# A change to a kernel

A Trainium2 kernel in raw Bass. Each change is traced through the code before it is run; then its result is given, and at the end why.

## The inputs

From the reference program:

~~~python
D_MODEL = 1024
BATCH = 1
SEQ = 512
DEPTH = 1
N_META = 16
D_MIX = D_MODEL
GLA_WIDTH = D_MIX // 2
GLA_HEADS = 4
GLA_DV = GLA_WIDTH // GLA_HEADS
GLA_DK = GLA_DV // 2
GLA_KEY_WIDTH = GLA_HEADS * GLA_DK
GLA_GATE_RANK = 16
GLA_TAU = 16.0
GLA_CHUNK = 64
SWA_WIDTH = D_MIX - GLA_WIDTH
SWA_HEAD_DIM = 64
SWA_Q_HEADS = SWA_WIDTH // SWA_HEAD_DIM
SWA_KV_HEADS = 2
SWA_GROUP = SWA_Q_HEADS // SWA_KV_HEADS
SWA_KV_WIDTH = SWA_KV_HEADS * SWA_HEAD_DIM
WINDOW = 128
SWA_BLOCK = 128
ROPE_THETA = 10000.0
D_FF = 256 * ((8 * D_MODEL // 3 + 255) // 256)
NORM_EPS = 1e-6
NEG_INF = -1e30
IN_SPLITS = (GLA_KEY_WIDTH, GLA_KEY_WIDTH, GLA_WIDTH, GLA_WIDTH, GLA_GATE_RANK,
             SWA_WIDTH, SWA_KV_WIDTH, SWA_KV_WIDTH)
D_IN = sum(IN_SPLITS)
kernel_name = "hybrid_gla_swa_macaron_layer"
_drawn_inputs = setup_inputs
def setup_inputs(seed: int = 0) -> dict:
    key = jax.random.key(seed)
    ks = jax.random.split(key, 24)
    f32 = jnp.float32
    nrm = lambda k, shape, s: jax.random.normal(k, shape, f32) * s
    gain = lambda k, shape: 1.0 + 0.05 * jax.random.normal(k, shape, f32)
    Dp = DEPTH
    return {
        "x": jax.random.normal(ks[0], (BATCH, SEQ, D_MODEL), f32),
        "meta_tokens": nrm(ks[1], (N_META, D_MODEL), 1.0),
        "ffn1_pre_norm": gain(ks[2], (Dp, D_MODEL)),
        "ffn1_w_gate": nrm(ks[3], (Dp, D_MODEL, D_FF), D_MODEL ** -0.5),
        "ffn1_w_up": nrm(ks[4], (Dp, D_MODEL, D_FF), D_MODEL ** -0.5),
        "ffn1_w_down": nrm(ks[5], (Dp, D_FF, D_MODEL), D_FF ** -0.5),
        "ffn1_post_norm": gain(ks[6], (Dp, D_MODEL)),
        "mix_pre_norm": gain(ks[7], (Dp, D_MODEL)),
        "w_in": nrm(ks[8], (Dp, D_MODEL, D_IN), D_MODEL ** -0.5),
        "gla_w_a2": nrm(ks[9], (Dp, GLA_GATE_RANK, GLA_KEY_WIDTH), GLA_GATE_RANK ** -0.5),
        "gla_b_a": nrm(ks[10], (Dp, GLA_KEY_WIDTH), 0.1),
        "gla_out_norm": gain(ks[11], (Dp, GLA_DV)),
        "swa_sinks": nrm(ks[12], (Dp, SWA_Q_HEADS), 0.5),
        "swa_out_norm": gain(ks[13], (Dp, SWA_WIDTH)),
        "w_out": nrm(ks[14], (Dp, D_MIX, D_MODEL), D_MIX ** -0.5),
        "mix_post_norm": gain(ks[15], (Dp, D_MODEL)),
        "ffn2_pre_norm": gain(ks[16], (Dp, D_MODEL)),
        "ffn2_w_gate": nrm(ks[17], (Dp, D_MODEL, D_FF), D_MODEL ** -0.5),
        "ffn2_w_up": nrm(ks[18], (Dp, D_MODEL, D_FF), D_MODEL ** -0.5),
        "ffn2_w_down": nrm(ks[19], (Dp, D_FF, D_MODEL), D_FF ** -0.5),
        "ffn2_post_norm": gain(ks[20], (Dp, D_MODEL)),
    }
def setup_inputs(seed=0):
    import zlib
    import numpy as np
    out = dict(_drawn_inputs(seed))
    spreads = {}
    factors = {'gla_b_a': 3.452,
     'gla_out_norm': 2.949,
     'swa_sinks': 8.0,
     'ffn2_post_norm': 3.731,
     'swa_out_norm': 2.675}
    for name, (base, spread) in spreads.items():
        noise = np.random.default_rng([zlib.crc32(name.encode()), seed]).standard_normal(out[name].shape)
        drawn = base * np.exp(spread * noise) if base else spread * noise
        out[name] = __import__('jax').numpy.asarray(drawn.astype(out[name].dtype))
    for name, factor in factors.items():
        out[name] = (out[name] * factor).astype(out[name].dtype)
    return out
~~~

## The kernel

This version passes the check below. Parts that the changes do not touch are left out, as marked.

~~~python
from contextlib import ExitStack
import numpy as np
import concourse.bass as bass
from concourse import mybir
F32 = mybir.dt.float32
F32R = mybir.dt.float32r
U32 = mybir.dt.uint32
ALU = mybir.AluOpType
ACT = mybir.ActivationFunctionType
AX_X = mybir.AxisListType.X
P = 128
D_MODEL = 1024
SEQ = 512
N_META = 16
L = SEQ + N_META
D_FF = 2816
EPS = 1e-6
KD = D_MODEL // P
KF = D_FF // P
KH = KF // 2
GLA_HEADS, GLA_DK, GLA_DV, GATE_RANK = 4, 64, 128, 16
GLA_TAU = 16.0
SWA_HEADS, KV_HEADS, HEAD_DIM = 8, 2, 64
GROUP = SWA_HEADS // KV_HEADS
ROPE_THETA = 10000.0
NEG = -1e30
C = 128
NC = SEQ // C
SPAN = N_META + 2 * C
LEVELS = [64, 32, 16, 8, 4, 2, 1]
T_GA, T_GK, T_GQ, T_SV, T_SK, T_SQ, T_GV, T_GG = 0, 1, 3, 5, 6, 7, 11, 15
N_IN = 19
UP_UNITS, DOWN_UNITS = 2 * KF, 2 * KD
U_UP1 = 0
U_DOWN1 = U_UP1 + UP_UNITS
U_IN = U_DOWN1 + DOWN_UNITS
U_OUT = U_IN + N_IN
U_UP2 = U_OUT + KD
U_DOWN2 = U_UP2 + UP_UNITS
N_UNITS = U_DOWN2 + DOWN_UNITS
RAW, OPS = 4, 2
W_UP, W_DOWN = KD * P, KH * P
V_PRE1, V_POST1, V_PREM, V_POSTM, V_PRE2, V_POST2 = (KD * n for n in range(6))
V_SWA = 6 * KD
V_GLA = V_SWA + 4
V_BA = V_GLA + 1
V_SINK = V_BA + 2
V_EPS = V_SINK + SWA_HEADS
N_VEC = V_EPS + 2
N_PRE1, N_POST1, N_PREM, N_SWA, N_GLA, N_POSTM, N_PRE2, N_POST2 = 0, 1, 3, 4, 5, 6, 8, 9
BEFORE = {N_PRE1: 0, N_PREM: 1, N_PRE2: 3}
POST = {N_POST1: 0, N_POSTM: 1, N_POST2: 2}
HALVED = [1, 2, 1]
BLOCKS = 4
LEAD_LAG, SUM_STEP, SPREAD_STEP = (KD, KD - 2), 3, 5
POOL_TILES = (3, 6)
PAIR, PASSES = 2, NC * KV_HEADS * 2
def whole_tiles_before(post):
    return sum(KD - n for n in HALVED[:post])
def halves_before(post):
    return 2 * sum(HALVED[:post])
def norm_copies(norm):
    return norm + 1 - 2 * (norm > N_GLA)
def hybrid_layer(nc, x_t, vecs, up1, down1, w_in, w_a2, w_out, up2, down2, cos_t, sin_t, ident, select, band,
                 level_mask, out):
    ctx = ExitStack()
    with ctx:
        def sb(name, shape, dt, stack=ctx):
            return stack.enter_context(nc.sbuf_tensor(name, shape, dt))
        def sem(name):
            return ctx.enter_context(nc.semaphore(name))
# ... lines 72 to 93 left out
        with ExitStack() as s:
# ... lines 95 to 111 left out
            attn = sb("attn", [P, GLA_HEADS * SEQ], F32, s)
# ... lines 113 to 119 left out
            with ExitStack() as x:
                decay = sb("decay", [P, 2, SEQ], F32, x)
                lv_k = sb("lv_k", [P, 2, 2, SEQ], F32, x)
                lv_q = sb("lv_q", [P, 2, 2, SEQ], F32, x)
            with ExitStack() as x:
                scores = sb("scores", [P, 3, PAIR, SPAN], F32, x)
                p_t = sb("p_t", [P, PAIR, 2, C], F32, x)
                vs_tok = sb("vs_tok", [P, NC + 1, P], F32, x)
                vtok = sb("vtok", [P, NC + 1, 4 * P], F32, x)
        with ExitStack() as s:
            hid2_hi, hid2_lo = sb("hid2_hi", [P, KF, SEQ], F32R, s), sb("hid2_lo", [P, KF, SEQ], F32R, s)
# ... lines 131 to 137 left out
        ps = ctx.enter_context(nc.psum_tensor("ps", [P, 8, 512], F32))
# ... lines 139 to 160 left out
        lv_diff, lv_exp, lv_k_ready, lv_q_ready = sem("lv_diff"), sem("lv_exp"), sem("lv_k_ready"), sem("lv_q_ready")
        lv_scored, lv_taken = sem("lv_scored"), sem("lv_taken")
        turned, turned_out = sem("turned"), sem("turned_out")
        v_taken, swa_summed = sem("v_taken"), sem("swa_summed")
# ... lines 165 to 171 left out
        out_dve, out_pool, stored = sem("out_dve"), sem("out_pool"), sem("stored")
        def f32(ap):
            return ap.bitcast(F32)
        def unit(base, j, i=0):
            return base + j + RAW * i, (base + j) % RAW, (base + j) // RAW + i, (base + j) % OPS
        def in_psum(bank, n_tok):
            return ps[:, bank:bank + 2, 0:L // 2] if n_tok == L else ps[:, bank, 0:SEQ]
        def row(ap, n_tok):
            return ap.rearrange("p (b n) -> p b n", b=2) if n_tok == L else ap[:, 0:SEQ]
        def tokens(n_tok):
            return slice(L - n_tok, L)
        def half_cols(half, n_tok):
            return slice(half * (n_tok // 2), (half + 1) * (n_tok // 2))
        def h_cols(half, n_tok):
            start = L - n_tok + half * (n_tok // 2)
            return slice(start, start + n_tok // 2)
        def pool_tiles_before(k):
            return sum(n < k for n in POOL_TILES)
        def in_bank(j):
            return 2 * j if j < 3 else 2 * ((j - 3) % 2)
        in_dst = [None] * N_IN
        in_dst[T_GA] = proj[:, 15, :]
        in_dst[T_SK], in_dst[T_SV] = kv2[:, 0, :], kv2[:, 1, :]
        for t, at, count in ((T_GK, 0, 2), (T_GQ, 2, 2), (T_GV, 4, 4), (T_SQ, 8, 4), (T_GG, 12, 4)):
            for n in range(count):
                in_dst[t + n] = proj[:, at + n, :]
        ga = proj[0:GATE_RANK, 15, :]
        gk, gq = proj[:, 0:2, :], proj[:, 2:4, N_META:L]
        gv, gg = proj[:, 4:8, :], proj[:, 12:16, N_META:L]
        sk, sv = kv2[:, 0, :], kv2[:, 1, :]
        sq_heads = proj[:, 8:12, N_META:L]
        o_gla = proj[:, 0:4, 0:SEQ]
        o_swa = sq_heads
        z_log_t = attn[:, 0:2 * L].rearrange("p (t n) -> p t n", t=2)
        z_min = k_out[:, :, :]
        state = k_out[:, :, 0:SEQ].rearrange("p t (c n) -> p t c n", c=NC)
        attn_heads = attn[:, :].rearrange("p (h n) -> p h n", h=GLA_HEADS)
        GAP_Z = 2 * 3 + 1
        GAP_B, GAP_DECAY, GAP_LV = GAP_Z + 2, GAP_Z + 3, 2 * 6 + 1
        GAP_TURN = GAP_LV + len(LEVELS) + 1
        GAP_SWA = GAP_TURN + 1
        assert GAP_SWA + PASSES == 2 * N_IN
        FREE = slice(3 * P, 4 * P)
        v_work = {}
        for n in range(4):
            for b in (0, 2):
                v_work[2 * (T_GV + n + 1) + b // 2] = ("blocks", n, b)
        for n in (0, 2):
            v_work[2 * (T_GV + 5) + n // 2] = ("meta", n, 0)
        for c in range(NC):
            v_work[2 * (T_GV + 6) + c] = ("state", c, 0)
        assert min(v_work) >= GAP_SWA and max(v_work) == 2 * N_IN - 1
        def v_done(g):
            return sum(other < g for other in v_work)
        def swa_pass(p):
            return p // (NC * KV_HEADS), (p // KV_HEADS) % NC, p % KV_HEADS
        block = ctx.enter_context(nc.Block())
        @block.sync
        def _(sp):
            def load(src, base, j, width, i=0):
                u, slot, turn, _ = unit(base, j, i)
                if base + j >= RAW:
                    sp.wait_ge(lo_split, u - RAW + 1)
                sp.dma_start(raw[:, slot, 0:width], src[j + RAW * i]).then_inc(raw_landed[slot], 16)
            def stream(src, base, count, width, first=0):
                rounds = (count - first) // RAW
                with sp.Fori(0, rounds) as i:
                    for j in range(RAW):
                        load(src, base, first + j, width, i)
                for j in range(first + RAW * rounds, count):
                    load(src, base, j, width)
# ... lines 243 to 255 left out
            sp.wait_ge(unit_used, U_IN)
            for dst, src in ((cos_s[:, :], cos_t), (sin_s[:, :], sin_t), (wa2_s[:, :], w_a2),
                             (band_s[:, :, :], band), (lmask[:, :, :], level_mask)):
                sp.dma_start(dst, src).then_inc(table_landed, 16)
            stream(w_in, U_IN, N_IN, W_UP, first=4)
            stream(w_out, U_OUT, KD, W_UP)
# ... lines 262 to 273 left out
        def _(pe):
            def k_tile(slot, k, xh, xl, kx_, bank, n_tok, first, last):
                width = L // 2 if n_tok == L else SEQ
                wh, wl = w_hi[:, slot, k * P:(k + 1) * P], w_lo[:, slot, k * P:(k + 1) * P]
                for n in range(n_tok // width):
                    dst, cols = ps[:, bank + n, 0:width], slice(n * width, (n + 1) * width)
                    pe.matmul(dst, wh, xh[:, kx_, cols], start=first, stop=False)
                    pe.matmul(dst, wh, xl[:, kx_, cols], start=False, stop=False)
                    mm = pe.matmul(dst, wl, xh[:, kx_, cols], start=False, stop=last)
                return mm
            def products(base, j, i, xh, xl, k0, nk, bank, n_tok, first=True, last=True, after=None):
                u, _, _, slot = unit(base, j, i)
                pe.wait_ge(lo_split, u + 1)
                for k in range(nk):
                    mm = k_tile(slot, k, xh, xl, k0 + k, bank, n_tok, first and k == 0, last and k == nk - 1)
                    if k == nk - 1:
                        mm.then_inc(unit_used, 1)
                    if after and k in after:
                        after[k]()
            def half_k_tile(slot, k, xh, xl, kx_, dst, half, n_tok, first, last):
                wh, wl = w_hi[:, slot, k * P:(k + 1) * P], w_lo[:, slot, k * P:(k + 1) * P]
                cols = half_cols(half, n_tok)
                pe.matmul(dst, wh, xh[:, kx_, cols], start=first, stop=False)
                pe.matmul(dst, wh, xl[:, kx_, cols], start=False, stop=False)
                return pe.matmul(dst, wl, xh[:, kx_, cols], start=False, stop=last)
            def half_norm_sum(norm, half, n_tok):
                post, w = POST[norm], n_tok // BLOCKS
                pe.wait_ge(half_summed, halves_before(post) + HALVED[post] * (half + 1))
                for b in range(2):
                    at = (2 * half + b) * w
                    mm = pe.matmul(ps[0:2, 4 + 2 * half, 0:w], select_s[:, 15 - b:17 - b], sumsq[:, at:at + w],
                                   start=b == 0, stop=b == 1)
                mm.then_inc(norm_summed, 1)
            def half_spread(norm, half, n_tok):
                pe.wait_ge(norm_ready, norm + half + 1)
                w = n_tok // BLOCKS
                for b in range(2):
                    mm = pe.matmul(ps[:, 5 + 2 * half, b * w:(b + 1) * w], ident_s[0:2, b:b + 1].broadcast_to([2, P]),
                                   stat[0:2, (norm + half) % 2, 0:w], start=True, stop=True)
                mm.then_inc(norm_spread, 1)
# ... lines 314 to 355 left out
            def lead_pair(base, xh, xl, banks, n_tok, ready):
# ... lines 357 to 369 left out
                mm.then_inc(unit_used, 1)
            def block_sums(norm, srcs, n_tok, bank, rows=BLOCKS, row0=0, start=True, stop=True):
                w = n_tok // BLOCKS
                for n, src in enumerate(srcs):
                    for b in range(BLOCKS):
                        at = row0 + b
                        mm = pe.matmul(ps[0:rows, bank, 0:w], select_s[:, 15 - at:15 - at + rows],
                                       src[:, b * w:(b + 1) * w], start=start and n == 0 and b == 0,
                                       stop=stop and n == len(srcs) - 1 and b == BLOCKS - 1)
                if stop:
                    mm.then_inc(norm_summed, 1)
            def spread(norm, n_tok, bank, rows=BLOCKS):
                pe.wait_ge(norm_ready, norm + 1)
                w = n_tok // BLOCKS
                for b in range(rows):
                    if rows > BLOCKS:
                        dst = ps[:, bank + 2 * (b // BLOCKS), (b % BLOCKS) * w:(b % BLOCKS + 1) * w]
                    elif n_tok == L:
                        dst = ps[:, bank + b // 2, (b % 2) * w:(b % 2 + 1) * w]
                    else:
                        dst = ps[:, bank, b * w:(b + 1) * w]
                    mm = pe.matmul(dst, ident_s[0:rows, b:b + 1].broadcast_to([rows, P]), stat[0:rows, norm % 2, 0:w],
                                   start=True, stop=True)
                mm.then_inc(norm_spread, 1)
            def pre_sum(norm, n_tok, bank):
                if norm == N_PRE1:
                    pe.wait_ge(select_landed, 32)
                pe.wait_ge(summed, (KD - 1) * (BEFORE[norm] + (1 if norm == N_PRE1 else 2)))
                block_sums(norm, [sumsq], n_tok, bank)
            def ffn_up(base, tile0, xh, xl, n_tok, norm):
                def tile(t, j, q, i=0):
                    pe.wait_ge(gu_evicted, tile0 + t - 1)
                    products(base, j, i, xh, xl, 0, KD, 4 * q, n_tok)
                    products(base, j + 1, i, xh, xl, 0, KD, 4 * q + 2, n_tok)
# ... lines 404 to 418 left out
                def tile(d, j, q, i=0):
                    if isinstance(d, int) and d == 0:
                        pe.wait_ge(hid_ready, hid0 + KF - 2)
                        pe.wait_ge(gu_evicted, hid0 + KF - 1)
                    else:
                        if not (isinstance(d, int) and tile0 + d < 2):
                            pe.wait_ge(y_evicted, tile0 + d - 1)
                    products(base, j, i, hi, lo, 0, KH, 2 * q, n_tok, last=False)
                    if isinstance(d, int) and d == 0:
                        pe.wait_ge(hid_ready, hid0 + KF)
                    products(base, j + 1, i, hi, lo, KH, KH, 2 * q, n_tok, first=False)
                tile(0, 0, 0)
                tile(1, 2, 1)
                with pe.Fori(1, KD // 2 - 1) as i:
                    tile(2 * i, 0, 0, i)
                    tile(2 * i + 1, 2, 1, i)
                tile(KD - 2, 2 * KD - 4, 0)
                last_pair(base + 2 * KD - 2, norm, hi, lo, KH, (2, 2), n_tok, [tile0 + KD - 2] * 2, 3, 9)
            def gate_logits():
                pe.wait_ge(table_landed, 16 * 5)
                pe.wait_ge(proj_evicted, 3)
                for t in range(2):
                    for n in range(2):
                        mm = pe.matmul(ps[:, 4 + 2 * t + n, 0:L // 2], wa2_s[:, t * P:(t + 1) * P],
                                       ga[:, n * L // 2:(n + 1) * L // 2], start=True, stop=True)
                mm.then_inc(z_done, 1)
            def level_scores(lv):
                diagonal = lv == len(LEVELS)
                if not diagonal:
                    pe.wait_ge(lv_k_ready, lv + 1)
                    pe.wait_ge(lv_q_ready, lv + 1)
                if lv:
                    pe.wait_ge(lv_taken, lv)
                for head in range(GLA_HEADS):
                    rows = slice(64 * (head % 2), 64 * (head % 2) + 64)
                    for c in range(NC):
                        cols = slice(c * C, (c + 1) * C)
                        if diagonal:
                            kl, ql = gk[rows, head // 2, N_META + c * C:N_META + (c + 1) * C], gq[rows, head // 2, cols]
                        else:
                            kl, ql = lv_k[rows, lv % 2, head // 2, cols], lv_q[rows, lv % 2, head // 2, cols]
                        mm = pe.matmul(ps[:, 4 + head, cols], kl, ql, start=True, stop=True)
                mm.then_inc(lv_scored, 1)
            def turn_early():
                pe.wait_ge(lv_taken, len(LEVELS) + 1)
                pe.wait_ge(k_out_ready, 1)
                for b in range(NC):
                    pe.transpose(ps[:, 4, b * P:(b + 1) * P], sv[:, N_META + b * C:N_META + (b + 1) * C], ident_s[:, :])
                pe.transpose(ps[0:N_META, 5, 0:P], sv[:, 0:N_META], ident_s[:, :])
                for c in range(NC - 1):
                    for t in range(2):
                        col = (c % 2) * 2 * P + t * P
                        pe.transpose(ps[:, 6 + c // 2, col:col + P], k_out[:, t, N_META + c * C:N_META + (c + 1) * C],
                                     ident_s[:, :])
                for t in range(2):
                    mm = pe.transpose(ps[0:N_META, 7, (2 + t) * P:(3 + t) * P], k_out[:, t, 0:N_META], ident_s[:, :])
                mm.then_inc(turned, 1)
            def gla_work(kind, n, b):
                if kind == "blocks":
                    pe.wait_ge(proj_evicted, T_GV + n + 1)
                    for i in range(2):
                        at = N_META + (b + i) * C
                        pe.transpose(ps[:, 4 + i, FREE], gv[:, n, at:at + C], ident_s[:, :])
                elif kind == "meta":
                    for i in range(2):
                        pe.transpose(ps[0:N_META, 4 + i, FREE], gv[:, n + i, 0:N_META], ident_s[:, :])
                else:
                    rows = C if n else N_META
                    for head in range(GLA_HEADS):
                        at = 64 * (head % 2)
                        pe.matmul(ps[at:at + 64, 4 + head // 2, FREE], ktok[0:rows, n, head * 64:head * 64 + 64],
                                  vtok[0:rows, n, head * P:(head + 1) * P], start=True, stop=True)
            def swa_scores(p):
                pair, c, g = swa_pass(p)
# ... lines 493 to 495 left out
                else:
                    pe.wait_ge(turned_out, 1)
                    pe.wait_ge(kx_ready, 1 + 2 * NC)
                if v_done(GAP_SWA + p):
                    pe.wait_ge(v_taken, v_done(GAP_SWA + p))
                if GAP_SWA + p in v_work:
                    gla_work(*v_work[GAP_SWA + p])
                for n in range(PAIR):
                    mm = pe.matmul(ps[:, 4 + n, 0:SPAN], sq_heads[rows, PAIR * pair + n, c * C:(c + 1) * C],
                                   kx[rows, c, :], start=True, stop=True)
                mm.then_inc(s_done, 1)
            def swa_turn(p):
# ... lines 508 to 518 left out
            def swa_values(p):
                pair, c, g = swa_pass(p)
                pe.wait_ge(p_taken, p + 1)
                cols = slice(64 * g, 64 * g + 64)
                dst = ps[64 * g:64 * g + 64, 7, PAIR * C:2 * PAIR * C]
                pe.matmul(dst, vs_tok[0:N_META, 0, cols], p_tm[:, :, :], start=True, stop=False)
                if c:
                    pe.matmul(dst, vs_tok[:, c, cols], p_t[:, :, 0, :], start=False, stop=False)
                pe.matmul(dst, vs_tok[:, c + 1, cols], p_t[:, :, 1, :], start=False, stop=True).then_inc(pv_done, 1)
            def gap_first(g):
                if g == 2 * 2:
                    pre_sum(N_PREM, L, 6)
                if g == 2 * 2 + 1:
                    spread(N_PREM, L, 6)
                p = g - GAP_SWA
                if 0 <= p - 3:
                    swa_values(p - 3)
            def gap(g):
                if g == GAP_Z:
                    gate_logits()
                if 0 <= g - GAP_LV <= len(LEVELS):
                    level_scores(g - GAP_LV)
                if g == GAP_TURN:
                    turn_early()
                p = g - GAP_SWA
                if 0 <= p - 2:
                    swa_turn(p - 2)
                if 0 <= p < PASSES:
                    swa_scores(p)
            ffn_up(U_UP1, 0, xa_hi, xa_lo, L, N_PRE1)
            ffn_down(U_DOWN1, 0, 0, hid1_hi, hid1_lo, L, N_POST1)
            lead_halves(U_IN, N_POST1, xb_hi, xb_lo, (in_bank(0), in_bank(1)), L, BEFORE[N_PREM] * KD)
            for j in range(2, N_IN):
                if j == 2:
                    pe.wait_ge(r_ready, norm_copies(N_POST1 + 1))
                elif j < 5:
                    pe.wait_ge(proj_evicted, j - 2)
                else:
                    pe.wait_ge(proj_evicted, j - 1)
                products(U_IN, j, 0, xb_hi, xb_lo, 0, KD, in_bank(j), L, after={
                    1: lambda: gap_first(2 * j), 3: lambda: gap(2 * j),
                    5: lambda: gap_first(2 * j + 1), 7: lambda: gap(2 * j + 1)})
            def gla_output(head):
                rows = slice(64 * (head % 2), 64 * (head % 2) + 64)
                if head == 0:
                    pe.wait_ge(v_taken, len(v_work) - 1)
                    pe.wait_ge(q_in_ready, 1)
                    pe.wait_ge(proj_evicted, N_IN)
                for c in range(NC):
                    cols = slice(c * C, (c + 1) * C)
                    pe.matmul(ps[:, head, cols], vtok[:, c + 1, head * P:(head + 1) * P], attn_heads[:, head, cols],
                              start=True, stop=False)
                    if head == 0 and c == NC - 1:
                        pe.wait_ge(v_taken, len(v_work))
                    mm = pe.matmul(ps[:, head, cols], state[rows, head // 2, c, :], q_in[rows, head // 2, cols],
                                   start=False, stop=True)
                mm.then_inc(og_done, 1)
            gap_first(2 * N_IN)
            gla_output(0)
            gap(2 * N_IN)
            gla_output(1)
            gap_first(2 * N_IN + 1)
            gap(2 * N_IN + 1)
            gla_output(2)
            gap_first(2 * N_IN + 2)
            gla_output(3)
            pe.wait_ge(swa_summed, 1 + 2 * NC)
            block_sums(N_SWA, [swa_sq[:, 0, :]], SEQ, 6)
            for head in range(GLA_HEADS):
                pe.wait_ge(og_squared, head + 1)
                block_sums(N_GLA, [gla_sq[:, head, :]], SEQ, 7, rows=GLA_HEADS * NC, row0=head * NC, start=head == 0,
                           stop=head == GLA_HEADS - 1)
                if head == 1:
                    spread(N_SWA, SEQ, 6)
            def cat_arrived(k):
                if k == 0:
                    pe.wait_ge(og_taken, GLA_HEADS)
                if k == 1:
                    spread(N_GLA, SEQ, 1, rows=GLA_HEADS * NC)
                pe.wait_ge(cat_ready, k + 1)
            def out_tile(t, n):
                pe.wait_ge(y_evicted, KD + t - 1)
                pe.wait_ge(lo_split, U_OUT + t + 1)
                for k in range(KD):
                    mm = k_tile((U_OUT + n) % OPS, k, cat_hi, cat_lo, k, 2 * n, SEQ, k == 0, k == KD - 1)
                mm.then_inc(unit_used, 1)
# ... lines 605 to 614 left out
        def _(act):
            def split_hi(base, j, width, i=0):
                u, raw_slot, turn, slot = unit(base, j, i)
                if base + j >= OPS:
                    act.wait_ge(unit_used, u - OPS + 1)
                act.wait_ge(raw_landed[raw_slot], 16 * (turn + 1))
                act.activation(w_hi[:, slot, 0:width], raw[:, raw_slot, 0:width], ACT.Copy).then_inc(hi_split, 1)
            def root(norm, w, bank, n_feat, rows=BLOCKS, half_step=False):
                act.wait_ge(norm_summed, norm + 1)
                if norm >= 2:
                    act.wait_ge(norm_spread, norm - 1)
                col = V_EPS + half_step
                act.activation(stat[0:rows, norm % 2, 0:w], ps[0:rows, bank, 0:w], ACT.Sqrt,
                               bias=vec[0:rows, col:col + 1], scale=(4.0 if half_step else 1.0) / n_feat).then_inc(rms_ready, 1)
            def preload_sqrt():
                act.activation(small_root[:, :], carry[:, 0:1], ACT.Sqrt).then_inc(act_step, 1)
            def operand_tile(k):
                act.activation(xa_hi[:, k, :], h[:, k, :], ACT.Copy, scale=vec[:, V_PRE1 + k:V_PRE1 + k + 1]).then_inc(x_hi, 1)
                if k >= 3:
                    act.wait_ge(summed, k - 2)
                act.activation(sq[:, k % 2, :] if k else sumsq[:, :], h[:, k, :], ACT.Square).then_inc(squared, 1)
            def half_operand(norm, half, k, n_tok, xh, v0):
                before, turn = pool_tiles_before(k), BEFORE[norm] - 1 + half
                if k in POOL_TILES:
                    act.wait_ge(h_pool, len(POOL_TILES) * turn + before + 1)
                else:
                    act.wait_ge(h_updated, (KD - len(POOL_TILES)) * turn + k - before + 1)
                act.activation(xh[:, k, half_cols(half, n_tok)], h[:, k, h_cols(half, n_tok)], ACT.Copy,
                               scale=vec[:, v0 + k:v0 + k + 1]).then_inc(x_hi, 1)
            def half_square(half, k, n_tok, squares):
                cols = half_cols(half, n_tok)
                act.activation(squares[:, k, cols], h[:, k, h_cols(half, n_tok)], ACT.Square).then_inc(squared, 1)
            def hidden_tile(tile0, t, hi, n_tok):
                act.wait_ge(gate_scaled, tile0 + t + 1)
                act.activation(gate[:, 0:n_tok], gate[:, 0:n_tok], ACT.Silu).then_inc(silu_done, 1)
                act.wait_ge(hid_written, tile0 + t + 1)
                act.activation(hi[:, t, :], up[:, 0:n_tok], ACT.Copy).then_inc(hid_hi, 1)
# ... lines 652 to 676 left out
            def result_tile(d, y, v0, norm, used, n_tok):
                act.wait_ge(unit_used, used)
                if d == 0:
                    act.wait_ge(norm_summed, norm)
                if d >= 3:
                    act.wait_ge(y_summed, whole_tiles_before(POST[norm]) - POST[norm] + d - 2)
                src = in_psum(2 * (d % 2), n_tok)
                act.activation(row(sq[:, d % 2, :] if d else sumsq, n_tok), src, ACT.Square).then_inc(y_squared, 1)
                act.activation(row(y[:, d, :], n_tok), src, ACT.Copy, scale=vec[:, v0 + d:v0 + d + 1]).then_inc(y_evicted, 1)
# ... lines 686 to 700 left out
            def half_root(norm, half, n_tok, half_step):
                root(norm + half, n_tok // BLOCKS, 4 + 2 * half, D_MODEL, rows=2, half_step=half_step)
# ... lines 703 to 721 left out
            def ffn_down(base, y, v0, norm, n_tok):
                preload_sqrt()
                for d in range(KD - 1):
                    split_hi(base, 2 * d + 2, W_DOWN)
                    split_hi(base, 2 * d + 3, W_DOWN)
                    result_tile(d, y, v0, norm, base + 2 * d + 2, n_tok)
            def gate_logs():
                act.wait_ge(z_done, 1)
                for t in range(2):
                    act.activation(row(z_log_t[:, t, :], L), in_psum(4 + 2 * t, L), ACT.Abs,
                                   bias=vec[:, V_BA + t:V_BA + t + 1]).then_inc(z_log, 1)
            def gate_logs_rest():
                act.wait_ge(z_log, 2)
                act.activation(z_log_t, z_log_t, ACT.Exp, scale=-1.0).then_inc(z_log, 1)
                act.wait_ge(z_log, 3)
                act.activation(z_log_t, z_log_t, ACT.Ln, bias=1.0).then_inc(z_log, 1)
            def chunk_decays():
                act.wait_ge(b_ready, 1)
                act.activation(q_in[:, :, :], b_real[:, :, :], ACT.Exp, scale=1 / GLA_TAU).then_inc(q_exp, 1)
                act.activation(dec[:, :, :], b_real[:, :, C - 1:SEQ:C], ACT.Exp, scale=1 / GLA_TAU).then_inc(q_exp, 1)
                act.wait_ge(k_diff, 1)
                act.activation(k_out[:, :, :], k_out[:, :, :], ACT.Exp, scale=1 / GLA_TAU).then_inc(k_exp, 1)
            def level_decays(lv):
                m = LEVELS[lv]
                act.wait_ge(lv_diff, lv + 1)
                d = decay[:, :, :].rearrange("p t (n x) -> p (t n) x", x=2 * m)
                act.activation(d[:, :, 0:m], d[:, :, 0:m], ACT.Exp, scale=-1 / GLA_TAU).then_inc(act_step, 1)
                act.activation(d[:, :, m:2 * m], d[:, :, m:2 * m], ACT.Exp, scale=1 / GLA_TAU).then_inc(lv_exp, 1)
            def take_turned():
                act.wait_ge(turned, 1)
                act.activation(vs_tok[:, 1:NC + 1, :], ps[:, 4, :].rearrange("p (b n) -> p b n", b=NC), ACT.Copy)\
                   .then_inc(act_step, 1)
                act.activation(vs_tok[0:N_META, 0, :], ps[0:N_META, 5, 0:P], ACT.Copy).then_inc(act_step, 1)
                act.activation(ktok[:, 1:NC, :], ps[:, 6:8, :].rearrange("p b (c n) -> p (b c) n", c=2)[:, 0:NC - 1, :],
                               ACT.Copy).then_inc(act_step, 1)
                act.activation(ktok[0:N_META, 0, :], ps[0:N_META, 7, 2 * P:4 * P], ACT.Copy).then_inc(turned_out, 1)
            def swa_out(p):
                pair, c, g = swa_pass(p)
                act.wait_ge(pv_done, p + 1)
                rows, cols = slice(64 * g, 64 * g + 64), slice(c * C, (c + 1) * C)
                src = ps[rows, 7, PAIR * C:2 * PAIR * C].rearrange("p (n t) -> p n t", n=PAIR)
                heads = slice(PAIR * pair, PAIR * pair + PAIR)
                act.activation(swa_sq[rows, heads, cols], src, ACT.Square).then_inc(act_step, 1)
                act.activation(o_swa[rows, heads, cols], src, ACT.Copy).then_inc(pv_evicted, 1)
            def swa_evict(p):
                act.wait_ge(p_turned, p + 1)
                src = ps[:, 6, :].rearrange("p (n b t) -> p n b t", n=PAIR, b=2)
                if swa_pass(p)[1]:
                    act.activation(p_t[:, :, :, :], src, ACT.Copy).then_inc(act_step, 1)
                else:
                    act.activation(p_t[:, :, 1, :], src[:, :, 1, :], ACT.Copy).then_inc(act_step, 1)
                act.activation(p_tm[:, :, :], ps[0:N_META, 7, 0:PAIR * C].rearrange("p (n t) -> p n t", n=PAIR),
                               ACT.Copy).then_inc(p_taken, 1)
            def swa_exp(p):
                act.wait_ge(s_max, p + 1)
                for n in range(PAIR):
                    act.activation(scores[:, p % 3, n, :], scores[:, p % 3, n, :], ACT.Exp,
                                   bias=small[:, p % 3, 0, n:n + 1], accum_out=small[:, p % 3, 1, n:n + 1])\
                       .then_inc(act_step, 1)
                act.activation(small[:, p % 3, 2, :], small[:, p % 3, 2, :], ACT.Exp).then_inc(s_exp, 1)
# ... lines 782 to 849 left out
        def _(dve):
            steps = [0]
            def link(ins):
                steps[0] += 1
                ins.then_inc(dve_step, 1)
                dve.wait_ge(dve_step, steps[0])
            def split_lo(base, j, width, i=0):
                u, raw_slot, _, slot = unit(base, j, i)
                dve.wait_ge(hi_split, u + 1)
                dve.tensor_tensor(w_lo[:, slot, 0:width], raw[:, raw_slot, 0:width], f32(w_hi[:, slot, 0:width]),
                                  ALU.subtract).then_inc(lo_split, 1)
            def reciprocal(norm, w, rows=BLOCKS):
                dve.wait_ge(rms_ready, norm + 1)
                dve.reciprocal(stat[0:rows, norm % 2, 0:w], stat[0:rows, norm % 2, 0:w]).then_inc(norm_ready, 1)
            def take_r(norm, n_tok, bank):
                dve.wait_ge(norm_spread, norm + 1)
                dve.tensor_copy(row(rnorm, n_tok), in_psum(bank, n_tok)).then_inc(r_ready, 1)
                dve.wait_ge(r_ready, norm_copies(norm))
            def low_part(k):
                dve.wait_ge(x_hi, k + 1)
                dve.scalar_tensor_tensor(out=xa_lo[:, k, :], in0=h[:, k, :], scalar=vec[:, V_PRE1 + k:V_PRE1 + k + 1],
                                         in1=f32(xa_hi[:, k, :]), op0=ALU.mult, op1=ALU.subtract).then_inc(x_ready, 1)
            def half_low_part(norm, half, k, n_tok, xh, xl, v0):
                dve.wait_ge(x_hi, KD * (BEFORE[norm] + half) + k + 1)
                cols = half_cols(half, n_tok)
                dve.scalar_tensor_tensor(out=xl[:, k, cols], in0=h[:, k, h_cols(half, n_tok)],
                                         scalar=vec[:, v0 + k:v0 + k + 1], in1=f32(xh[:, k, cols]),
                                         op0=ALU.mult, op1=ALU.subtract).then_inc(x_ready, 1)
            def half_take_r(norm, half, n_tok):
                dve.wait_ge(norm_spread, norm + half + 1)
                dve.tensor_copy(rnorm[:, half_cols(half, n_tok)], ps[:, 5 + 2 * half, 0:n_tok // 2]).then_inc(r_ready, 1)
                dve.wait_ge(r_ready, norm_copies(norm + half))
# ... lines 882 to 894 left out
            def add_half_squares(norm, half, n_tok):
                post, cols = POST[norm], half_cols(half, n_tok)
                for n in range(HALVED[post]):
                    at = halves_before(post) + half * HALVED[post] + n
                    dve.wait_ge(half_squared, at + 1)
                    if n:
                        dve.wait_ge(half_summed, at)
                    elif half == 0:
                        dve.wait_ge(y_summed, whole_tiles_before(post + 1) - (post + 1))
                    dve.tensor_tensor(sumsq[:, cols], sumsq[:, cols], sq[:, (KD - HALVED[post] + n) % 2, cols], ALU.add)\
                       .then_inc(half_summed, 1)
# ... lines 906 to 920 left out
                def second(k):
                    if k >= 2:
                        half_low_part(pre, 1, k - 2, n_tok, xh, xl, v_pre)
# ... lines 924 to 926 left out
            def add_squares(norm, d, n_tok):
                if d:
                    post = POST[norm]
                    dve.wait_ge(y_squared, whole_tiles_before(post) + d + 1)
                    n = whole_tiles_before(post) - post + d
                    if d > 1:
                        dve.wait_ge(y_summed, n - 1)
                    dve.tensor_tensor(sumsq[:, 0:n_tok], sumsq[:, 0:n_tok], sq[:, d % 2, 0:n_tok], ALU.add)\
                       .then_inc(y_summed, 1)
            def hidden_tile(base, tile0, t, q, hi, lo, n_tok):
                dve.wait_ge(unit_used, base + 2 * t + 2)
                dve.tensor_tensor(row(gate, n_tok), in_psum(4 * q, n_tok), row(rnorm, n_tok), ALU.mult).then_inc(gate_scaled, 1)
                dve.tensor_tensor(row(up, n_tok), in_psum(4 * q + 2, n_tok), row(rnorm, n_tok), ALU.mult).then_inc(gu_evicted, 1)
                dve.wait_ge(gu_evicted, tile0 + t + 1)
                dve.wait_ge(silu_done, tile0 + t + 1)
                dve.tensor_tensor(up[:, 0:n_tok], up[:, 0:n_tok], gate[:, 0:n_tok], ALU.mult).then_inc(hid_written, 1)
                dve.wait_ge(hid_hi, tile0 + t + 1)
                dve.tensor_tensor(lo[:, t, :], up[:, 0:n_tok], f32(hi[:, t, :]), ALU.subtract).then_inc(hid_ready, 1)
                dve.wait_ge(hid_ready, tile0 + t + 1)
# ... lines 946 to 972 left out
            def ffn_down(base, norm, n_tok):
                for d in range(KD - 1):
                    split_lo(base, 2 * d + 2, W_DOWN)
                    split_lo(base, 2 * d + 3, W_DOWN)
                    add_squares(norm, d, n_tok)
            def in_evict(j):
                dve.wait_ge(unit_used, U_IN + j + 1)
                src, dst = in_psum(in_bank(j), L), in_dst[j]
                if j == T_SK or T_SQ <= j < T_GV:
                    if j == T_SK:
                        dve.wait_ge(tables_scaled, 2)
                    link(dve.tensor_tensor(row(gate, L), src, row(sin_s, L), ALU.mult))
                    link(dve.stream_shuffle(up[:, :], gate[:, :], [(n + 16) % 32 for n in range(32)]))
                    link(dve.tensor_tensor(row(dst, L), src, row(cos_s, L), ALU.mult))
                    dve.tensor_tensor(dst, dst, up[:, :], ALU.add).then_inc(proj_evicted, 1)
                    dve.wait_ge(proj_evicted, j + 1)
                elif T_GQ <= j < T_GQ + 2:
                    dve.scalar_tensor_tensor(out=row(dst, L), in0=src, scalar=GLA_DK ** -0.5, in1=row(rnorm, L),
                                             op0=ALU.mult, op1=ALU.mult).then_inc(proj_evicted, 1)
                else:
                    dve.tensor_tensor(row(dst, L), src, row(rnorm, L), ALU.mult).then_inc(proj_evicted, 1)
            def z_minimum():
                dve.wait_ge(z_log, 2)
                for t in range(2):
                    dve.tensor_scalar(row(z_min[:, t, :], L), in_psum(4 + 2 * t, L), vec[:, V_BA + t:V_BA + t + 1], 0.0,
                                      ALU.add, ALU.min).then_inc(z_read, 1)
                dve.wait_ge(z_read, 2)
# ... lines 1000 to 1011 left out
            def key_differences():
                for t in range(2):
                    bt = b_real[:, t, :].rearrange("p (c n) -> p c n", n=C)
                    link(dve.tensor_tensor(k_out[:, t, N_META:L].rearrange("p (c n) -> p c n", n=C),
                                           bt[:, :, C - 1:C].broadcast_to([P, NC, C]), bt, ALU.subtract))
                dve.tensor_tensor(k_out[:, :, 0:N_META], b_meta[:, :, N_META - 1:N_META].broadcast_to([P, 2, N_META]),
                                  b_meta[:, :, :], ALU.subtract).then_inc(k_diff, 1)
            def level_differences(lv):
                m = LEVELS[lv]
                if lv:
                    dve.wait_ge(lv_k_ready, lv)
                    dve.wait_ge(lv_q_ready, lv)
                d = decay[:, :, :].rearrange("p t (n x) -> p (t n) x", x=2 * m)
                b = b_real[:, :, :].rearrange("p t (n x) -> p (t n) x", x=2 * m)
                dve.tensor_tensor(d, b, b[:, :, m - 1:m].broadcast_to([P, SEQ // m, 2 * m]), ALU.subtract)\
                   .then_inc(lv_diff, 1)
            def level_queries(lv):
                m = LEVELS[lv]
                dve.wait_ge(lv_exp, lv + 1)
                if lv < 2:
                    dve.wait_ge(lv_zeroed, 2)
                else:
                    dve.wait_ge(lv_scored, lv - 1)
                half = [ap.rearrange("p t (n x) -> p t n x", x=2 * m)[:, :, :, m:2 * m]
                        for ap in (lv_q[:, lv % 2, :, :], gq, decay[:, :, :])]
                dve.tensor_tensor(half[0], half[1], half[2], ALU.mult).then_inc(lv_q_ready, 1)
            def level_take(lv):
                dve.wait_ge(lv_scored, lv + 1)
                if lv == 0:
                    dve.wait_ge(attn_zeroed, 1)
                m = LEVELS[lv] if lv < len(LEVELS) else 0
                size = 2 * m or C
                a, n = GLA_HEADS * NC, C // size
                dst, src = [ap.rearrange("p (a n x) -> p a n x", a=a, x=size)[:, :, :, m:size]
                            for ap in (attn[:, :], ps[:, 4:8, :].rearrange("p h n -> p (h n)"))]
                mask = lmask[:, lv:lv + 1, :].rearrange("p a (n x) -> p a n x", x=size)[:, :, :, m:size]
                dve.copy_predicated(dst, mask.broadcast_to([P, a, n, size - m]), src).then_inc(lv_taken, 1)
                dve.wait_ge(lv_taken, lv + 1)
            def swa_mask(p):
                pair, c, g = swa_pass(p)
                sc = scores[:, p % 3, :, :]
                neg_max = small[:, p % 3, 0, :]
                sink = vec[:, V_SINK + GROUP * g + PAIR * pair:V_SINK + GROUP * g + PAIR * pair + PAIR]
                dve.wait_ge(s_done, p + 1)
                if p >= 3:
                    dve.wait_ge(p_turned, p - 2)
                which = min(c, 1)
                dve.scalar_tensor_tensor(out=sc, in0=ps[:, 4:4 + PAIR, 0:SPAN], scalar=HEAD_DIM ** -0.5,
                                         in1=band_s[:, which:which + 1, :].broadcast_to([P, PAIR, SPAN]),
                                         op0=ALU.mult, op1=ALU.add).then_inc(s_masked, 1)
                dve.wait_ge(s_masked, p + 1)
                link(dve.tensor_reduce(neg_max, sc, AX_X, ALU.max))
                link(dve.tensor_tensor(neg_max, neg_max, sink, ALU.max))
                link(dve.tensor_scalar(neg_max, neg_max, -1.0, None, ALU.mult))
                dve.tensor_tensor(small[:, p % 3, 2, :], sink, neg_max, ALU.add).then_inc(s_max, 1)
            def take_gla_work(kind, n, b):
                if kind == "blocks":
                    dve.tensor_copy(vtok[:, 1 + b:3 + b, n * P:(n + 1) * P], ps[:, 4:6, FREE]).then_inc(v_taken, 1)
                elif kind == "meta":
                    dst = vtok[0:N_META, 0, n * P:(n + 2) * P].rearrange("p (n x) -> p n x", n=2)
                    dve.tensor_copy(dst, ps[0:N_META, 4:6, FREE]).then_inc(v_taken, 1)
                elif n == 0:
                    dve.wait_ge(turned, 1)
# ... lines 1075 to 1084 left out
            def swa_norm(p):
                rowsum, sink_exp = small[:, p % 3, 1, :], small[:, p % 3, 2, :]
                dve.wait_ge(s_exp, p + 1)
                link(dve.tensor_tensor(rowsum, rowsum, sink_exp, ALU.add))
                link(dve.reciprocal(rowsum, rowsum))
                for n in range(PAIR):
                    ins = dve.tensor_scalar(scores[:, p % 3, n, :], scores[:, p % 3, n, :], rowsum[:, n:n + 1], None, ALU.mult)
                    if n < PAIR - 1:
                        link(ins)
                ins.then_inc(s_normed, 1)
            def gap(g):
# ... lines 1096 to 1119 left out
                if g == GAP_DECAY + 2:
                    level_differences(1)
                    level_queries(1)
                if 0 <= g - GAP_LV <= len(LEVELS):
                    lv = g - GAP_LV
                    if lv + 2 < len(LEVELS):
                        level_differences(lv + 2)
                    level_take(lv)
                    if lv + 2 < len(LEVELS):
                        level_queries(lv + 2)
                if g == GAP_LV:
# ... lines 1131 to 1158 left out
            def cat_low(k):
                src = o_swa[:, k, :] if k < 4 else o_gla[:, k - 4, :]
                dve.wait_ge(cat_hi_done, k + 1)
                dve.tensor_tensor(cat_lo[:, k, :], src, f32(cat_hi[:, k, :]), ALU.subtract).then_inc(cat_ready, 1)
# ... lines 1163 to 1206 left out
        def _(pool):
            def add_square(norm, cols, half, k, square):
                pool.wait_ge(squared, KD * (BEFORE[norm] + half) + k + 1)
                if k > 1:
                    pool.wait_ge(summed, (KD - 1) * (BEFORE[norm] + half) + k - 1)
                so_far = square(0) if k == 1 else sumsq[:, cols]
                pool.tensor_tensor(sumsq[:, cols], so_far, square(k), ALU.add).then_inc(summed, 1)
            def half_residual(norm, half, y, n_tok, done):
                pool.wait_ge(r_ready, norm_copies(norm + half))
                cols, to = half_cols(half, n_tok), h_cols(half, n_tok)
                for n, k in enumerate(POOL_TILES):
                    pool.tensor_tensor(y[:, k, cols], y[:, k, cols], rnorm[:, cols], ALU.mult).then_inc(y_scaled, 1)
                    pool.wait_ge(y_scaled, len(POOL_TILES) * (2 * POST[norm] + half) + n + 1)
                    pool.tensor_tensor(h[:, k, to], h[:, k, to], y[:, k, cols], ALU.add).then_inc(done, 1)
            def to_next_stage(post, pre, n_tok, y, squares):
                def add(half, tiles):
                    cols = half_cols(half, n_tok)
                    pool.wait_ge(norm_summed, post + half + 1)
                    for k in tiles:
                        add_square(pre, cols, half, k, lambda n: squares[:, n, cols])
                half_residual(post, 0, y, n_tok, h_pool)
                add(0, range(1, 4))
                half_residual(post, 1, y, n_tok, h_pool)
                add(0, range(4, KD))
                add(1, range(1, KD))
            def level_keys(lv):
                m = LEVELS[lv]
                pool.wait_ge(lv_exp, lv + 1)
                if lv < 2:
                    pool.wait_ge(lv_zeroed, 2)
                else:
                    pool.wait_ge(lv_scored, lv - 1)
                half = [ap.rearrange("p t (n x) -> p t n x", x=2 * m)[:, :, :, 0:m]
                        for ap in (lv_k[:, lv % 2, :, :], gk[:, :, N_META:L], decay[:, :, :])]
                pool.tensor_tensor(half[0], half[1], half[2], ALU.mult).then_inc(lv_k_ready, 1)
            for k in range(1, KD):
                add_square(N_PRE1, slice(0, L), 0, k, lambda n: sq[:, n % 2, :] if n else sumsq[:, :])
            to_next_stage(N_POST1, N_PREM, L, y1, squares1)
            pool.memset(lv_k[:, :, :, :], 0.0).then_inc(lv_zeroed, 1)
            pool.memset(lv_q[:, :, :, :], 0.0).then_inc(lv_zeroed, 1)
            pool.memset(kx[:, 0, N_META:N_META + C], 0.0).then_inc(kx_ready, 1)
            pool.wait_ge(table_landed, 16 * 5)
# ... lines 1249 to 1251 left out
            pool.wait_ge(b_ready, 1)
            pool.memset(attn[:, :], 0.0).then_inc(attn_zeroed, 1)
            level_keys(0)
            level_keys(1)
# ... lines 1256 to 1283 left out
def rope_tables():
    half = HEAD_DIM // 2
    inv_freq = (1.0 / (np.float32(ROPE_THETA) ** (np.arange(0, HEAD_DIM, 2, dtype=np.float32) / np.float32(HEAD_DIM))))
    ang = inv_freq.astype(np.float32)[:, None] * np.arange(L, dtype=np.float32)[None, :]
    cos, sin = np.cos(ang), np.sin(ang)
    quarters = half // 2
    cos = np.concatenate([cos[:quarters]] * 2 + [cos[quarters:]] * 2)
    sin = np.concatenate([sin[:quarters], -sin[:quarters], sin[quarters:], -sin[quarters:]])
    return np.concatenate([cos] * 2).astype(np.float32), np.concatenate([sin] * 2).astype(np.float32)
def masks():
    t, s = np.arange(C)[:, None], np.arange(C)[None, :]
    meta = np.zeros((C, N_META), np.float32)
    own = np.where(s <= t, 0.0, NEG).astype(np.float32)
    before = np.where(s > t, 0.0, NEG).astype(np.float32)
    none = np.full((C, C), NEG, np.float32)
    band = np.stack([np.concatenate([meta, none, own], 1), np.concatenate([meta, before, own], 1)], 1)
    j, i = t, s
    levels = [(j // (2 * m) == i // (2 * m)) & (j % (2 * m) < m) & (i % (2 * m) >= m) for m in LEVELS]
    levels.append(j == i)
    return band, np.stack(levels, 1).astype(np.uint32)
def kernel(**inputs):
# ... lines 1305 to 1307 left out
    def tiles(w, k_tiles):
        return w.reshape(k_tiles, P, w.shape[1] // P, P).transpose(2, 1, 0, 3)
    def up_units(gate, up):
        both = np.stack([tiles(gate, KD), tiles(up, KD)], 1)
        return np.ascontiguousarray(both.reshape(UP_UNITS, P, W_UP))
    def down_units(w):
        t = tiles(w, KF).reshape(KD, P, 2, KH, P).transpose(0, 2, 1, 3, 4)
        return np.ascontiguousarray(t.reshape(DOWN_UNITS, P, W_DOWN))
    def columns(v):
        return v.reshape(-1, P).T
    def heads_side_by_side(w, axis):
        shape = w.shape
        w = np.moveaxis(w, axis, 0).reshape(KV_HEADS, GROUP, HEAD_DIM, -1).transpose(1, 0, 2, 3)
        return np.moveaxis(w.reshape((SWA_HEADS * HEAD_DIM,) + tuple(np.delete(shape, axis))), 0, axis)
    def halves_exchangeable(w):
        w = w.reshape(D_MODEL, -1, 2, 2, HEAD_DIM // 4).transpose(0, 1, 3, 2, 4)
        return w.reshape(D_MODEL, -1)
    w_in = a["w_in"][0]
    at = np.cumsum([0, 256, 256, 512, 512, GATE_RANK, 512, 128, 128])
# ... lines 1327 to 1352 left out
    aps = [nc.dram_tensor(name, v.shape, mybir.dt.from_np(v.dtype), kind="ExternalInput").ap()
           for name, v in arrays.items()]
    out = nc.dram_tensor("out", (P, KD, SEQ), F32, kind="ExternalOutput").ap()
# ... lines 1356 to 1360 left out
~~~

## The check

Each version is built for the chip and then run in the instruction-level simulator with its race detector on. The run must end, and the outputs must be finite and agree with the reference within bounds. A version can fail by a data race, a semaphore race, a deadlock, NaN or inf, wrong values, a read of memory that it has not written, or a refusal by the build. The simulator fills memory that was never written with NaN and refuses most reads of bytes that still belong to an earlier tile. The race detector takes semaphore waits and drains, with what follows from them, as order. Queue order serves between TensorE's matmuls and transposes, except in the row-tile case below; on another engine it does not order a compute instruction's write after an earlier compute instruction's read, whatever the distance. It also counts as data races, when nothing orders them, two engines on one PSUM bank and 32-partition quadrant, reads included; two matmuls from different row tiles of one tiling mode into one bank and quadrant; and two Pool instructions in which different Q7 cores both read or both write the same 16 partitions, the cores being counted from each operand's start partition. A wait on an engine's compute instruction covers its earlier compute instructions. Most reads of SBUF or PSUM bytes last written under another tensor's name are refused, padding included.

## Change 1, to the kernel above

~~~diff
--- before.py
+++ after.py
@@ -447,17 +447,21 @@
                 if not diagonal:
                     pe.wait_ge(lv_k_ready, lv + 1)
                     pe.wait_ge(lv_q_ready, lv + 1)
-                if lv:
-                    pe.wait_ge(lv_taken, lv)
+                if lv >= 2:
+                    pe.wait_ge(lv_taken, lv if diagonal else lv - 1)
                 for head in range(GLA_HEADS):
                     rows = slice(64 * (head % 2), 64 * (head % 2) + 64)
                     for c in range(NC):
                         cols = slice(c * C, (c + 1) * C)
                         if diagonal:
                             kl, ql = gk[rows, head // 2, N_META + c * C:N_META + (c + 1) * C], gq[rows, head // 2, cols]
+                            dst = ps[:, 4 + head, cols]
                         else:
-                            kl, ql = lv_k[rows, lv % 2, head // 2, cols], lv_q[rows, lv % 2, head // 2, cols]
-                        mm = pe.matmul(ps[:, 4 + head, cols], kl, ql, start=True, stop=True)
+                            m, at = LEVELS[lv], (head % 2 * NC + c) * C // 2
+                            kl = lv_k[rows, lv % 2, head // 2, cols]
+                            ql = lv_q[rows, lv % 2, head // 2, cols].rearrange("p (n x) -> p n x", x=2 * m)[:, :, m:2 * m]
+                            dst = ps[:, 4 + 2 * (lv % 2) + head // 2, at:at + C // 2].rearrange("p (n x) -> p n x", x=m)
+                        mm = pe.matmul(dst, kl, ql, start=True, stop=True)
                 mm.then_inc(lv_scored, 1)
             def turn_early():
                 pe.wait_ge(lv_taken, len(LEVELS) + 1)
@@ -1042,8 +1046,10 @@
                 m = LEVELS[lv] if lv < len(LEVELS) else 0
                 size = 2 * m or C
                 a, n = GLA_HEADS * NC, C // size
-                dst, src = [ap.rearrange("p (a n x) -> p a n x", a=a, x=size)[:, :, :, m:size]
-                            for ap in (attn[:, :], ps[:, 4:8, :].rearrange("p h n -> p (h n)"))]
+                bank = 4 + 2 * (lv % 2) if m else 4
+                dst = attn[:, :].rearrange("p (a n x) -> p a n x", a=a, x=size)[:, :, :, m:size]
+                src = ps[:, bank:bank + (2 if m else 4), :].rearrange("p h n -> p (h n)")\
+                    .rearrange("p (a n x) -> p a n x", a=a, x=size - m)
                 mask = lmask[:, lv:lv + 1, :].rearrange("p a (n x) -> p a n x", x=size)[:, :, :, m:size]
                 dve.copy_predicated(dst, mask.broadcast_to([P, a, n, size - m]), src).then_inc(lv_taken, 1)
                 dve.wait_ge(lv_taken, lv + 1)
~~~

### Trace

1. The diff, hunk by hunk.
- Hunk 1a, `level_scores` (TensorE): the wait on `lv_taken` now applies from lv 2 and asks for `lv - 1`, or `lv` on the diagonal (lv 7). It touches `lv_taken` and PSUM banks 4 to 7.
- Hunk 1b: for lv 0 to 6 the moving operand `ql` shrinks to the upper half of each 2m block of `lv_q`. `dst` becomes 64 columns at `at = (head % 2 * NC + c) * C // 2` in bank `4 + 2 * (lv % 2) + head // 2`. The diagonal keeps `ps[:, 4 + head, cols]`.
- Hunk 2, `level_take` (VectorE): `src` becomes two banks from `4 + 2 * (lv % 2)`, or four banks from 4 on the diagonal. `dst` in `attn` and `mask` keep their form.

2. Shapes and legality of the new operands. For lv 0, m = 64, so `ql` is [64, 1, 64] and `dst` is [128, 1, 64]. For lv 3, m = 8, they are [64, 8, 8] and [128, 8, 8]. For lv 6, m = 1, they are [64, 64, 1] and [128, 64, 1], with `ql` stepping by 2. Each matmul moves 64 elements and writes 64 fp32 columns. The largest `at` is (4 + 3) × 64 = 448, ending at 512, so the output stays inside one bank. `kl` and `ql` both start at partition `64 * (head % 2)`, and partitions come from dim 0 only. `ql` is in SBUF and `dst` is fp32 PSUM. `copy_predicated` has one PSUM input. No hardware rule is broken by these operands.

3. Does `src` line up with `dst`? `dst` has a = 16 entries indexed head × 4 + c. `src` spans 1024 columns, which is 16 × n × m with n × m = 64. Head 0, c 0 lies at flat 0, so a = 0. Head 1, c 2 lies at `at` = 384, so a = 6 = 1 × 4 + 2. Head 2, c 0 lies in the second bank at flat 512, so a = 8. Head 3, c 3 lies at 512 + 448 = 960, so a = 15. On the diagonal m = 0 and size = 128, and four banks give 2048 = 16 × 1 × 128. The mapping is exact. Every column read was written by that level's 16 matmuls, each with `start=True, stop=True`, so the written bits play no part.

4. Who writes the operand bytes? `level_queries` writes `[:, :, :, m:2 * m]` of `lv_q[:, lv % 2]`, exactly the part now read, and `pe.wait_ge(lv_q_ready, lv + 1)` precedes the read. `kl` covers all 128 key columns, zeroed by `pool.memset(lv_k...)` and then written by `level_keys`. Stale rows from other levels are dropped by the mask. Reuse of the `lv % 2` slot waits on `lv_scored >= lv - 1`, which the change leaves in place.

5. The relaxed wait on `lv_taken`, run by level.
- lv 0 writes banks 4 and 5 with no wait.
- lv 1 writes banks 6 and 7, now with no wait. `level_take(0)` reads only banks 4 and 5.
- lv 2 writes 4 and 5 after `lv_taken >= 1`, the increment of take 0, which last read them.
- lv 3 writes 6 and 7 after `lv_taken >= 2`, take 1.
- lv 6 writes 4 and 5 after `lv_taken >= 5`, take 4, while take 5 may still read 6 and 7.
- lv 7 writes 4 to 7 after `lv_taken >= 7`, takes 0 to 6.

Can TensorE share a bank with a take in flight? Each wait names the previous reader of the same pair, so it cannot. `lv_taken` has one incrementing instruction on one engine, and lowering a wait adds no cycle.

6. Earlier users of banks 6 and 7, met by lv 1 without the removed wait. `gate_logs` (ScalarE) and `z_minimum` (VectorE) read banks 4 to 7. `pe.wait_ge(lv_q_ready, lv + 1)` is met by `level_queries`, a VectorE instruction behind `lv_exp`, a ScalarE increment. By the check's rule such a wait covers each engine's earlier instructions. `z_minimum` feeds `b_real`, which `level_differences` reads, but the placing lines in the VectorE `gap` and `sum_log_a` are left out. The printed lines show nothing unordered here.

7. Row tiles inside one level. `rows = slice(64 * (head % 2), 64 * (head % 2) + 64)` gives a contraction of 64 partitions. Heads 0 and 2 start at partition 0, and heads 1 and 3 start at partition 64. The Trainium skill, in "TensorE: Matmul & The Clock Gate", states that the row tile position comes from where the operands start in SBUF. It also states that matmuls in distinct row groups run concurrently. So even and odd heads are different row tiles of one tiling mode.

Before the change the bank was `4 + head`, one per head. Now it is `4 + 2 * (lv % 2) + head // 2`. For lv 0:
- head 0, rows 0 to 63, bank 4, columns 0 to 255;
- head 1, rows 64 to 127, bank 4, columns 256 to 511;
- head 2, rows 0 to 63, bank 5, columns 0 to 255;
- head 3, rows 64 to 127, bank 5, columns 256 to 511.

Every `dst` is `ps[:, ...]` with 128 key columns in `kl`, so each matmul writes all four quadrants.

8. Is anything placed between head 0, c 3 and head 1, c 0? The loop body holds only `mm = pe.matmul(dst, kl, ql, start=True, stop=True)`. The waits stand before the loop, and `mm.then_inc(lv_scored, 1)` follows the last of 16 matmuls. The two neighbours have queue order only, which the check does not accept across row tiles. The Trainium skill, in "PSUM — Partial Sum Buffer", says different row tiles may not access one bank at the same time and that software must synchronise them. It measured a collision error for such writes into one bank and quadrant, and disjoint columns do not help. This is a bank conflict in bank 4 at lv 0.

9. A constant of the passing code seems to disagree. `gla_output` writes `ps[:, head, cols]`, one bank per head, with a 128-row matmul followed by a 64-row one. Those are different tiling modes, with one row tile of each mode per bank. The state matmuls in `gla_work` write `ps[at:at + 64, 4 + head // 2, FREE]`, where both heads read from partition 0 and write different quadrants. Neither case matches step 8. The `rows` line of `swa_scores` is left out. The finding of step 8 stands on the printed lines of `level_scores`.

10. Remaining places. Levels 1 to 6 repeat the pairing in banks 6 and 7 or 4 and 5. The diagonal keeps one head per bank, and its wait for `lv_taken >= 7` follows lv 6 through `lv_scored`. `turn_early` still waits for `lv_taken >= 8`. No allocation changes.

11. Weighing. Shapes, mapping and the relaxed `lv_taken` waits close. The one fault found is two matmuls from row tiles 0 and 64 writing bank 4 on the same quadrants with no semaphore between them. It does not depend on schedule and is met at the first level, gap 13, before any score from `attn` is used. A build refusal of the three-dimensional matmul operands is only possible and has no support in the printed lines. The forecast is a data race, reported as a PSUM bank conflict in `level_scores(0)`.

Verdict before the run: it fails with a data race (chance of passing: 6 in 100).

### Result

The version failed with a data race.

~~~text
PsumBankConflict: PSUM bank conflict (core 0): PE WRITE(ps) and the earlier PE WRITE(ps) both use PSUM bank 4, partitions 0-31, and nothing orders them: the earlier instruction is PE instruction #3536 and engine PE is only synchronized with PE instructions through #3484. PSUM collision: two Tensor Engine matmuls from different row tiles (stationary operands at SBUF partitions 0 and 64, tiling mode 64x128) write the same PSUM bank quadrant (partitions 0-127 and 0-127) without ordering. The PE array runs different row tiles of one tiling mode concurrently; on trn2 this is NRT error 1004 (PSUM_COLLISION) at 4 or more fp32 columns per matmul and silently wrong sums at 1-2 columns.
Prior Instruction I-2078 :  PE Matmult out=[dt.float32@ps_set+2240:[[4096, 128], [1, 64]]] in=[dt.float32@lv_q_set+448:[[2048, 64], [1, 64]], dt.float32@lv_k_set+384:[[2048, 64], [1, 128]]] start_tensor_calc=True stop_tensor_calc=True tile_size=(64, 128) tile_position=(0, 0) 
Current Instruction I-2079 :  PE Matmult out=[dt.float32@ps_set+2304:[[4096, 128], [1, 64]]] in=[dt.float32@lv_q_set+131136:[[2048, 64], [1, 64]], dt.float32@lv_k_set+131072:[[2048, 64], [1, 128]]] start_tensor_calc=True stop_tensor_calc=True tile_size=(64, 128) tile_position=(64, 0) 
~~~

## Trying a fix

Step 8 found this fault: ps+2240 is head 0, c 3 and ps+2304 is head 1, c 0, both in bank 4 at level 0, from row tiles (0, 0) and (64, 0). A repair can give each bank one row tile per level; reordering `attn` to match keeps `level_take` whole.

~~~diff
--- before.py
+++ after.py
@@ -456,10 +456,10 @@
                         if diagonal:
                             kl, ql = gk[rows, head // 2, N_META + c * C:N_META + (c + 1) * C], gq[rows, head // 2, cols]
-                            dst = ps[:, 4 + head, cols]
+                            dst = ps[:, 4 + 2 * (head % 2) + head // 2, cols]
                         else:
-                            m, at = LEVELS[lv], (head % 2 * NC + c) * C // 2
+                            m, at = LEVELS[lv], (head // 2 * NC + c) * C // 2
                             kl = lv_k[rows, lv % 2, head // 2, cols]
                             ql = lv_q[rows, lv % 2, head // 2, cols].rearrange("p (n x) -> p n x", x=2 * m)[:, :, m:2 * m]
-                            dst = ps[:, 4 + 2 * (lv % 2) + head // 2, at:at + C // 2].rearrange("p (n x) -> p n x", x=m)
+                            dst = ps[:, 4 + 2 * (lv % 2) + head % 2, at:at + C // 2].rearrange("p (n x) -> p n x", x=m)
                         mm = pe.matmul(dst, kl, ql, start=True, stop=True)
                 mm.then_inc(lv_scored, 1)
@@ -571,5 +571,6 @@
                 for c in range(NC):
                     cols = slice(c * C, (c + 1) * C)
-                    pe.matmul(ps[:, head, cols], vtok[:, c + 1, head * P:(head + 1) * P], attn_heads[:, head, cols],
+                    pe.matmul(ps[:, head, cols], vtok[:, c + 1, head * P:(head + 1) * P],
+                              attn_heads[:, 2 * (head % 2) + head // 2, cols],
                               start=True, stop=False)
                     if head == 0 and c == NC - 1:
~~~

Within a level, even heads now use the first bank of the pair and odd heads the second, so no bank meets two row tiles. Across levels the `lv_taken` waits order the reuse, the diagonal included. Scores, diagonal and `gla_output` all use head order 0, 2, 1, 3. The risks are a left-out reader of `attn` in the old order, which would give wrong values, and an early user of banks 6 and 7. Both look small. Chance of passing: 88 in 100.

The patched version passed the check.

The run confirms that the patched version builds, runs without a race and gives values within bounds; it was not run on a chip. The patch cures the fault: each bank now meets one row tile per level. It adds no wait and gives up neither the halved operands nor the relaxed `lv_taken` waits. No run tested a hunk alone. That no left-out line reads `attn` in the old head order was a guess, which the run bears out.

## Why change 1 failed

The rule, in the message and in the Trainium skill's "PSUM — Partial Sum Buffer": different row tiles of one tiling mode may not write one bank and quadrant unsynchronised, even at disjoint columns. Before the change, `ps[:, 4 + head, cols]` gave each head its own bank within a level, and the wait on `lv_taken` ordered the levels. That page measured error 1004 at 4 or more fp32 columns, and these matmuls write 64, so a chip would be harmed too (not run).

The trace in hindsight. The forecast of a data race was right. Steps 7 and 8 decided it. The doubt in step 11 about a build refusal of the three-dimensional operands is settled: the kernel built and ran. Step 6 rested on left-out lines (`gap`, `sum_log_a`) for the order of `z_minimum`, and step 9 on the left-out `rows` line of `swa_scores`. The patched version keeps the relaxed wait `lv if diagonal else lv - 1`, and its pass agrees with steps 5 and 6 in the simulator only.

To carry over. When a change packs several matmul outputs into one PSUM bank, list each matmul's operand start partition: matmuls from different row tiles of one tiling mode that write the same quadrants need separate banks, or a wait or an explicit drain between them, since disjoint columns and queue order do not suffice.
